# A change to a kernel

A Trainium2 kernel in Tile. Each change is traced through the code before it is run; then its result is given, and at the end why.

## The inputs

From the reference program:

~~~python
D_MODEL = 1024
BATCH = 1
SEQ = 512
DEPTH = 1
N_MEM = 256
NSA_WIDTH = D_MODEL // 2
HG_WIDTH = D_MODEL - NSA_WIDTH
NSA_HEAD_DIM = 64
NSA_HEADS = NSA_WIDTH // NSA_HEAD_DIM
NSA_KV_GROUPS = 2
NSA_HPG = NSA_HEADS // NSA_KV_GROUPS
CMP_BLOCK = 32
CMP_STRIDE = 16
CMP_HIDDEN = 256
SEL_BLOCK = 64
SEL_TOP_N = 16
WINDOW = 512
Q_BLOCK = 128
FORCE_BONUS = 1.0e4
HG_KEY_DIM = 128
HG_VAL_DIM = 128
HG_HEADS = HG_WIDTH // HG_VAL_DIM
HG_CHUNK = 64
XA_HEADS = 4
XA_HEAD_DIM = D_MODEL // XA_HEADS
MOE_GROUPS = 4
MOE_EXPERTS_PER_GROUP = 8
MOE_N_EXPERTS = MOE_GROUPS * MOE_EXPERTS_PER_GROUP
MOE_TOP_K = 2
MOE_D_FF = 512
MOE_BLOCK = 128
DEEPNORM_ALPHA = (2.0 * DEPTH) ** 0.25
DEEPNORM_BETA = (8.0 * DEPTH) ** -0.25
LN_EPS = 1e-5
RMS_EPS = 1e-6
NEG_INF = -1e30
NSA_Q_COLS = NSA_HEADS * NSA_HEAD_DIM
NSA_KV_COLS = NSA_KV_GROUPS * NSA_HEAD_DIM
NSA_GATE_COLS = NSA_HEADS * 3
HG_QF_COLS = HG_HEADS * HG_KEY_DIM
HG_IV_COLS = HG_HEADS * HG_VAL_DIM
~~~

The reference program's inputs, by name, type and shape:

~~~text
x: float32 [1, 512, 1024]
mem: float32 [1, 256, 1024]
w_in: float32 [1, 1024, 3352]
cmp_pe_k: float32 [1, 32, 64]
cmp_pe_v: float32 [1, 32, 64]
cmp_w1_k: float32 [1, 2048, 256]
cmp_w2_k: float32 [1, 256, 64]
cmp_w1_v: float32 [1, 2048, 256]
cmp_w2_v: float32 [1, 256, 64]
nsa_norm_g: float32 [1, 512]
hg_lb_logits: float32 [2, 512]
hg_norm_g: float32 [1, 128]
w_out: float32 [1, 1024, 1024]
ln1_g: float32 [1, 1024]
ln1_b: float32 [1, 1024]
xa_wq: float32 [1, 1024, 1024]
xa_wk: float32 [1, 1024, 1024]
xa_wv: float32 [1, 1024, 1024]
xa_wo: float32 [1, 1024, 1024]
ln2_g: float32 [1, 1024]
ln2_b: float32 [1, 1024]
moe_w_group: float32 [1, 1024, 4]
moe_b_group: float32 [1, 4]
moe_w_expert: float32 [1, 1024, 32]
moe_b_expert: float32 [1, 32]
moe_w_gate: float32 [1, 32, 1024, 512]
moe_w_up: float32 [1, 32, 1024, 512]
moe_w_down: float32 [1, 32, 512, 1024]
ln3_g: float32 [1, 1024]
ln3_b: float32 [1, 1024]
~~~

## The kernel

This version passes the check below. Parts that the changes do not touch are left out, as marked.

~~~python
from contextlib import ExitStack
from itertools import zip_longest
import numpy as np
import concourse.bacc as bacc
import concourse.bass as bass
import concourse.tile as tile
from concourse import mybir
from concourse.bass_utils import run_bass_kernel_spmd
F32 = mybir.dt.float32
F32R = mybir.dt.float32r
BF16 = mybir.dt.bfloat16
I32 = mybir.dt.int32
U8 = mybir.dt.uint8
AF = mybir.ActivationFunctionType
OP = mybir.AluOpType
AX = mybir.AxisListType
P = 128
S = 512
D = 1024
NT = S // P
KD = D // P
NEG = -1e30
ALPHA = 2.0 ** 0.25
LN_EPS = 1e-5
RMS_EPS = 1e-6
NE = 32
FF = 512
RING_A, RING_B, RING_C = 7, 7, 4
EARLY, FILLS = 5, (1, 1, 1, 2)
NOWHERE = 65536.0
COUNT = "an expert has 512 tokens at most"
FITS = "a block starts below the number of token-expert pairs, 1024"
def body(ctx, tc, A, out):
    nc = tc.nc
    V, SC, PO, PE, SP = nc.vector, nc.scalar, nc.gpsimd, nc.tensor, nc.sync
    const = ctx.enter_context(tc.tile_pool(name="const", bufs=1))
    lnp = ctx.enter_context(tc.tile_pool(name="lnp", bufs=4))
    psum = ctx.enter_context(tc.tile_pool(name="psum", bufs=1, space=bass.MemoryType.PSUM))
    cA = ctx.enter_context(ExitStack())
    cna = cA.enter_context(tc.tile_pool(name="cna", bufs=1))
    soft = cA.enter_context(tc.tile_pool(name="soft", bufs=2))
    strm = cA.enter_context(tc.tile_pool(name="strm", bufs=3))
    one = cA.enter_context(tc.tile_pool(name="one", bufs=1))
    res = cA.enter_context(tc.tile_pool(name="res", bufs=1))
    cR = ctx.enter_context(ExitStack())
    two = cR.enter_context(tc.tile_pool(name="two", bufs=1, side="right"))
    def slot(tag, name, shape, dt=F32):
        pool = res if tag[0] == "x" else one if tag[0] == "r" else two
        return pool.tile([P] + list(shape), dt, name=name, tag=tag)
    BANKS = {"ps": 4, "pj": 2, "ph": 2}
    turn = [0]
    def bank(name, tag=None):
        if tag is None:
            tag = ("ps", "pj", "ps", "ph", "ps", "pj", "ps", "ph")[turn[0] % 8]
            turn[0] += 1
        return psum.tile([P, 512], F32, name=name, tag=tag, bufs=BANKS[tag])
    def f(ap):
        return ap.bitcast(F32)
    def mm(o, l, r, start, stop):
        PE.matmul(o, l, r, start=start, stop=stop, skip_group_check=True)
    def mm3(o, lh, ll, rh, rl, start, stop):
        mm(o, lh, rh, start, False)
        mm(o, lh, rl, False, False)
        mm(o, ll, rh, False, stop)
    def parts(hi, lo, src, scale=None):
        if scale is None:
            SC.copy(hi, src)
            V.tensor_tensor(lo, src, f(hi), OP.subtract)
        else:
            SC.activation(hi, src, AF.Copy, scale=scale)
            V.scalar_tensor_tensor(lo, src, scale, f(hi), op0=OP.mult, op1=OP.subtract)
    SC.preload_act_table_set("natural_log_exp_and_others")
    xn = [slot(f"r{a}", f"xn{a}", [2, D]) for a in range(2)]
    for i in range(NT):
        (SP if i % 2 == 0 else SC).dma_start(xn[i // 2][:, i % 2, :], A["x"][0, i * P:(i + 1) * P, :])
    jmp = soft.tile([P, P], F32, name="jmp", tag="Pt")
    PO.iota(jmp, pattern=[[1, P]], base=0, channel_multiplier=-1, allow_small_or_imprecise_dtypes=True)
    ident = const.tile([P, P], F32, name="ident")
    V.tensor_scalar(ident, jmp, 0.0, None, op0=OP.is_equal)
    identb = cna.tile([P, P], BF16, name="identb")
    V.tensor_scalar(identb, jmp, 0.0, None, op0=OP.is_equal)
    maskb = cna.tile([P, P], BF16, name="maskb")
    V.tensor_scalar(maskb, jmp, 0.0, NEG, op0=OP.is_gt, op1=OP.mult)
    before = const.tile([P, P], BF16, name="before")
    V.tensor_scalar(before, jmp, 0.0, None, op0=OP.is_gt)
    ones = cna.tile([P, P], F32, name="ones")
    PO.memset(ones, 1.0)
    epsr = const.tile([P, 2], F32, name="epsr")
    PO.memset(epsr[:, 0:1], RMS_EPS)
    PO.memset(epsr[:, 1:2], LN_EPS)
    sm = soft.tile([48, P], F32, name="sm", tag="Pt")
# ... lines 92 to 98 left out
    def stream(todo, look=2, place={}, halves=None, in_order=0, on_dve=0):
        halves = halves or [(n, a) for n in range(len(todo)) for a in range(2)]
        raws = {}
        for n in range(len(halves) + look):
            if n < len(halves):
                t, a = halves[n]
                w = sum(s.shape[1] for s in todo[t])
                raw = cna.tile([P, 4, w], F32, name="raw", tag="raw", bufs=3)
# ... lines 107 to 111 left out
            if n >= look:
# ... lines 113 to 115 left out
                else:
                    hl = strm.tile([P, 2, 4, raw.shape[2]], F32R, name="hl", tag="hl", bufs=3)
                cp = SC.copy(hl[:, 0], raw)
                if n - look < in_order:
                    tc.keep_in_program_order(cp)
                (V if n - look < on_dve else PO).tensor_tensor(hl[:, 1], raw, f(hl[:, 0]), OP.subtract)
                yield hl
    def proj_parts(ws, rhs, outs):
        for a in range(2):
            w = next(ws)
            for c, o in enumerate(outs):
                cs = slice(c * P, (c + 1) * P)
                for k in range(4):
                    n = 4 * a + k
                    mm3(o, w[:, 0, k, cs], w[:, 1, k, cs], rhs(0, n), rhs(1, n), n == 0, n == KD - 1)
                yield
    def proj_T(ws, rhs, outs):
        for _ in proj_parts(ws, rhs, outs):
            pass
    def proj_N(ws, lhs, outs, ends=None):
        for a in range(2):
            w = next(ws)
            for i, o in enumerate(outs):
                for k in range(4):
                    n = 4 * a + k
                    mm3(o, lhs(0, n, i), lhs(1, n, i), w[:, 0, k, :], w[:, 1, k, :], n == 0 and i % 2 == 0, n == KD - 1)
                if a == 1 and ends:
                    ends(i)
    def halves_of_banks(name, n, tag=None):
        bs = [bank(name, tag) for _ in range(n // 2)]
        return bs, [bs[i // 2][:, (i % 2) * 256:(i % 2) * 256 + 256] for i in range(n)]
    def cols(c, n):
        return win[:, c:c + n]
    c0 = 1304
    CF, CQ, CI, CG = c0 + 512, c0, c0 + 1024, c0 + 1536
# ... lines 151 to 156 left out
    for i in range(NT):
        for a in range(2):
            ps = bank("pst")
            for k in range(4):
                PE.transpose(ps[:, k * P:(k + 1) * P], xn[i // 2][:, i % 2, (4 * a + k) * P:(4 * a + k + 1) * P], ident)
            ts = slice(i * P, (i + 1) * P)
            parts(xT[0][a][:, :, ts], xT[1][a][:, :, ts], ps.rearrange("p (k t) -> p k t", t=P))
    def x_rhs(r, n):
        return xT[r][n // 4][:, n % 4, :]
    def x_lhs(r, n, i):
        return xT[r][n // 4][:, n % 4, i * P:(i + 1) * P]
    CT = slot("r3", "CT", [2, 2, S])
    pk = [bank("psc") for _ in range(2)]
# ... lines 170 to 175 left out
    KK = [slot(f"k{s}", f"KK{s}", [2, 2, S], F32R) for s in range(2)]
# ... lines 177 to 184 left out
    ps = bank("pssm")
    PE.transpose(ps[:, 0:48], sm, ident[:48, :48])
    smT = cna.tile([P, 48], F32, name="smT")
# ... lines 188 to 190 left out
    lbt = cna.tile([P, 4, 4], F32, name="lbt")
# ... lines 192 to 198 left out
    lb = cna.tile([P, 2, 4], F32, name="lb")
    V.tensor_tensor(lb[:, 0, :], lbt[:, 1, :], lbt[:, 3, :], OP.mult)
    V.tensor_scalar(lb[:, 1, :], lb[:, 0, :], -1.0, 1.0, op0=OP.mult, op1=OP.add)
    lm = cna.tile([P, 8, P], U8, name="lm")
    xor = soft.tile([P, 2, P], I32, name="xor", tag="PT", bufs=3)
# ... lines 204 to 206 left out
    xf = soft.tile([P, 2, P], F32, name="xf", tag="PT", bufs=3)
# ... lines 208 to 214 left out
    QS = [slot(f"q{a}", f"QS{a}", [4, S], F32R) for a in range(2)]
# ... lines 216 to 228 left out
    VN = slot("r5", "VN", [2, NT * 256])
    CMs = VN[:, 1].rearrange("p (a c) -> p a c", a=2)
    VN = VN[:, 0].rearrange("p (i c) -> p i c", c=256)
    bs, os_ = halves_of_banks("psv", NT)
# ... lines 233 to 237 left out
    gT = soft.tile([24, S], F32, name="gT", tag="Pt")
    SC.copy(gT, pg[0:24, :])
    ps = bank("psg2")
    for i in range(NT):
        PE.transpose(ps[:, i * 24:(i + 1) * 24], gT[:, i * P:(i + 1) * P], ident[:24, :24])
    G = cna.tile([P, NT, 24], F32, name="G")
    V.tensor_scalar(G, ps[:, 0:96].rearrange("p (i c) -> p i c", c=24), -80.0, None, op0=OP.max)
    SC.activation(G, G, AF.Exp, scale=-1.0)
    V.tensor_scalar(G, G, 1.0, None, op0=OP.add)
# ... lines 247 to 270 left out
    hid = soft.tile([P, 2, 256], F32, name="hid", tag="PT", bufs=3)
# ... lines 272 to 274 left out
    V.tensor_scalar(hu, hu, 0.044715, 1.0, op0=OP.mult, op1=OP.add)
    V.tensor_tensor(hu, hu, hid, OP.mult)
    V.tensor_scalar(hu, hu, -20.0, None, op0=OP.max)
    SC.activation(hu, hu, AF.Exp, scale=-2.0 * float(np.sqrt(2.0 / np.pi)))
    V.tensor_scalar(hu, hu, 1.0, None, op0=OP.add)
    V.reciprocal(hu, hu)
    V.tensor_tensor(hid, hid, hu, OP.mult)
    ps = bank("pshT", "ph")
    for c in range(2):
        PE.transpose(ps[:, c * P:(c + 1) * P], hid[:, c * P:(c + 1) * P], ident)
    hT = spare[:, 256:512].rearrange("p (c t) -> p c t", t=P)
# ... lines 286 to 289 left out
    ps = bank("pskc", "ph")
    for c in range(2):
        mm(ps[:, 0:64], w2[0][:, c, :], hT[:, c, 0:64], c == 0, c == 1)
    KC = slot("r2", "KC", [2, 8, P], F32R)
# ... lines 294 to 298 left out
    VC = cna.tile([P, 2, 2, P], F32, name="VC")
    PO.memset(VC, 0.0)
    for g in range(2):
        ps = bank("psvc", "ph")
# ... lines 303 to 309 left out
    V.tensor_scalar(cval, cval, 0.0, None, op0=OP.is_ge)
    V.memset(cval[:, :, 31:32], 0.0)
    V.tensor_scalar(cneg, cval, -1.0, -NEG, op0=OP.add, op1=OP.mult)
    CC = slot("r3", "CC", [2, 2, S])
    ScT, PcT = CC[:, 0], CC[:, 1]
    for g in range(2):
        ps = bank("psct", "ph")
# ... lines 317 to 320 left out
    for i in range(NT):
        ps = bank("psc2", "ph")
# ... lines 323 to 325 left out
        st = soft.tile([P, 3, 8], F32, name="sct")
# ... lines 327 to 337 left out
        ps = bank("psc3", "ph")
# ... lines 339 to 343 left out
    ON = slot("x1", "ON", [4, S])
    def nsa_pair(hp, fill=None):
# ... lines 346 to 348 left out
        for b in range(2):
            for r in range(2):
                h = 2 * hp + r
                Pt = soft.tile([P, 1280], F32, name="Pt")
                st = soft.tile([P, 3, 4], F32, name="st")
# ... lines 354 to 372 left out
                PT = soft.tile([P, 1280], F32, name="PT", bufs=3)
# ... lines 374 to 394 left out
    F_ = slot("r0", "F", [4, S])
    K_ = slot("r1", "K", [4, S])
# ... lines 397 to 411 left out
    def hgrn_q():
        for c in range(2):
            pf = [bank("psq", "pj") for _ in range(2)]
            proj_T(ws, x_rhs, pf)
            for n in range(2):
                SC.copy(Q0[:, 2 * c + n], pf[n])
    HI = slot("r4", "HI", [NT, 512])
    def hgrn_i():
        for c in range(2):
            bs, os_ = halves_of_banks("psi", NT, "pj")
            proj_N(ws, x_lhs, os_)
            for n in range(2):
                SC.copy(HI[:, 2 * n:2 * n + 2, c * 256:(c + 1) * 256], bs[n].rearrange("p (i c) -> p i c", c=256))
    KL = K_
    OH = Q0
    def hgrn_head(h):
        ATT = cna.tile([P, 1280], F32, name="ATT", bufs=2)
        AD = ATT[:, 0:S].rearrange("p (a t) -> p a t", t=P)
        PO.memset(AD, 0.0)
        def level_out(n, lhs, rhs):
            ps = bank("psl", "ph")
            for a in range(4):
                ts = slice(a * P, (a + 1) * P)
                mm(ps[:, ts], lhs[:, ts], rhs[:, ts], a == 0, a == 3)
            V.copy_predicated(AD, lm[:, n, :].unsqueeze(1).to_broadcast([P, 4, P]),
                              ps.rearrange("p (a t) -> p a t", t=P))
        qu, kl, cm = QU[:, h], KL[:, h], F_[:, h]
        CM = CMs[:, h % 2]
# ... lines 440 to 453 left out
        QK = soft.tile([P, 3, P], F32, name="QK", tag="Pt")
# ... lines 455 to 459 left out
        ps = bank("psx", "ph")
# ... lines 461 to 475 left out
    QU = slot("r2", "QU", [4, S])
    def nsa(hp):
        for _ in nsa_pair(hp):
            pass
    def hgrn(*heads):
        for _ in zip_longest(*[hgrn_head(h) for h in heads]):
            pass
# ... lines 483 to 490 left out
    HG = slot("q0", "HG", [4, S])
    SG = slot("t3", "SG", [4, S])
    def gates():
        for c in range(2):
            pf = [bank("psgt", "pj") for _ in range(2)]
            yield from proj_parts(ws, x_rhs, pf)
            for n in range(2):
                V.tensor_copy(HG[:, 2 * c + n, :], pf[n])
# ... lines 499 to 502 left out
    def rms(rr, pr, n):
        SC.activation(rr, pr, AF.Ln, scale=1.0 / n, bias=epsr[:, 0:1])
        SC.activation(rr, rr, AF.Exp, scale=-0.5)
    SQ = slot("r1", "SQ", [4, S])
    RR = slot("r4", "RR", [4, S])
# ... lines 508 to 513 left out
    HH, HL, NH = (slot(f"t{r}", f"mix{r}", [4, S], F32R) for r in range(3))
    NL = slot("q1", "NL", [4, S], F32R)
    def wcols(nm):
        return [[A[nm][0][:, c * 256:(c + 1) * 256]] for c in range(4)]
    def gated():
        for h in range(0, 4, 2):
            hs = slice(h, h + 2)
            V.tensor_scalar(SG[:, hs], HG[:, hs], -43.0, None, op0=OP.max)
            SC.activation(SG[:, hs], SG[:, hs], AF.Exp, scale=-1.0)
            SC.activation(SG[:, hs], SG[:, hs], AF.Ln, bias=1.0)
            SC.activation(SG[:, hs], SG[:, hs], AF.Exp, scale=-1.0)
            V.tensor_tensor(SG[:, hs], SG[:, hs], HG[:, hs], OP.mult)
            V.tensor_tensor(OH[:, hs], OH[:, hs], SG[:, hs], OP.mult)
            SC.copy(HH[:, hs], OH[:, hs])
            V.tensor_tensor(HL[:, hs], OH[:, hs], f(HH[:, hs]), OP.subtract)
    wo_ = stream(wcols("w_out"), halves=[(0, 1), (1, 1), (0, 0), (1, 0), (2, 1), (2, 0), (3, 1), (3, 0)])
    om = {}
    def out_half(c, hi, lo, first, ends=None):
        w = next(wo_)
        if first:
            om[c] = halves_of_banks("psm", NT, ("pj", "ph", None, None)[c])[1]
        for i, o in enumerate(om[c]):
            ts = slice(i * P, (i + 1) * P)
            for k in range(4):
                mm3(o, hi[:, k, ts], lo[:, k, ts], w[:, 0, k, :], w[:, 1, k, :], first and k == 0 and i % 2 == 0,
                    not first and k == 3)
            if ends:
                ends(i)
            yield
    def fills():
        n = 0
        for _ in fill:
            n += 1
            yield
        gated()
        for _ in ws:
            pass
        for c in range(2):
            yield from out_half(c, HH, HL, True)
    fl = fills()
    def steps():
        for n in FILLS:
            for _ in range(n):
                next(fl)
            yield
# ... lines 559 to 563 left out
    for c in range(4):
        sq = soft.tile([P, S], F32, name="sq", tag="PT", bufs=3)
# ... lines 566 to 570 left out
    rr = soft.tile([P, S], F32, name="rr", tag="PT", bufs=3)
# ... lines 572 to 576 left out
    def bcast_rows(t, names):
        for n, nm in enumerate(names):
            SP.dma_start(t[:, n, :], A[nm].to_broadcast([P, D]))
        return t
    stats = {}
    def statistics(xs, i, c, key, n):
        if (key, i) not in stats:
            stats[key, i] = lnp.tile([P, 4, 6], F32, name="bst")[:, 0:n, :]
        V.bn_stats(stats[key, i][:, c, :], xs)
    def residual(xs, ps, i, c, key):
        V.scalar_tensor_tensor(xs, xs, ALPHA, ps, op0=OP.mult, op1=OP.add)
        statistics(xs, i, c, key, 4)
    def moments(i, key):
        ag = lnp.tile([P, 4], F32, name="bag")
        mean, rs = ag[:, 0:1], ag[:, 2:3]
        V.bn_aggr(ag[:, 0:2], stats[key, i].rearrange("p a b -> p (a b)"))
        V.tensor_scalar(mean, mean, -1.0, None, op0=OP.mult)
        SC.activation(rs, ag[:, 1:2], AF.Ln, bias=epsr[:, 1:2])
        SC.activation(rs, rs, AF.Exp, scale=-0.5)
        return mean, rs, ag[:, 3:4]
    def normalise(xt, mean, rs, shift, gb, spare=False):
        if spare:
            V.tensor_tensor(shift, mean, rs, OP.mult)
            SC.activation(xt, xt, AF.Identity, scale=rs, bias=shift)
            PO.tensor_tensor(xt, xt, gb[:, 0, :], OP.mult)
            PO.tensor_tensor(xt, xt, gb[:, 1, :], OP.add)
        else:
            V.scalar_tensor_tensor(xt, xt, mean, gb[:, 0, :], op0=OP.add, op1=OP.mult)
            V.scalar_tensor_tensor(xt, xt, rs, gb[:, 1, :], op0=OP.mult, op1=OP.add)
# ... lines 606 to 609 left out
    def tok(x, i):
        return x[i // 2][:, i % 2, :]
# ... lines 612 to 631 left out
    XV = [slot(f"r{r}", f"XV{r}", [2, D], F32R) for r in range(2)]
    ws = stream(wcols("xa_wv") + wcols("xa_wk") + wcols("xa_wq"))
    for c in range(4):
        bs, os_ = halves_of_banks("psxv", 2)
# ... lines 636 to 646 left out
    XK = [slot(f"k{r}", f"XK{r}", [KD, 256], F32R) for r in range(2)]
    for c in range(4):
        ps = [bank("psxk") for _ in range(2)]
# ... lines 650 to 652 left out
    XO = []
    for h in range(4):
        XQ = slot(f"q{h % 2}", "XQ", [2, 2, S], F32R)
# ... lines 656 to 659 left out
        Px = soft.tile([P, 1280], F32, name="Px", tag="Pt")[:, 0:1024].rearrange("p (i m) -> p i m", m=256)
        st = soft.tile([P, 3, 4], F32, name="st")
# ... lines 662 to 671 left out
        PXT = [soft.tile([P, 1280], F32R, name=f"PXT{r}", tag="PT", bufs=3)[:, 0:1024].rearrange("p (m t) -> p m t", t=S)
# ... lines 673 to 691 left out
    W = {}
    ringA = ctx.enter_context(tc.tile_pool(name="ringA", bufs=1, side="right", reuse_waits="tile"))
    ring = [(ringA, n) for n in range(RING_A)]
    cT = ctx.enter_context(ExitStack())
    rt = cT.enter_context(tc.tile_pool(name="rt", bufs=1, side="right", reuse_waits="tile"))
    cL = ctx.enter_context(ExitStack())
    late = cL.enter_context(tc.tile_pool(name="late", bufs=1, side="right", reuse_waits="tile"))
    sent = [0]
    def next_place(shape, name):
        pool, place = ring[sent[0] % len(ring)]
        sent[0] += 1
        return pool.tile([P] + shape, F32, name=name, tag=f"w{place}")
    def pump(n=6):
        for e, kind, hf in wsrc[sent[0]:sent[0] + n]:
            t = next_place([2, D] if kind == "d" else [4, FF], f"w{kind}")
            if kind == "d":
                src = A["moe_w_down"][0, e, hf * 256:(hf + 1) * 256, :]
            else:
                src = A["moe_w_gate" if kind == "g" else "moe_w_up"][0, e, hf * 512:(hf + 1) * 512, :]
            SP.dma_start(t, src.rearrange("(k p) c -> p k c", p=P))
            W[e, kind, hf] = t
    def more(ctx, name, places):
        assert sent[0] == len(ring)
        pool = ctx.enter_context(tc.tile_pool(name=name, bufs=1, reuse_waits="tile"))
        ring.extend((pool, len(ring) + n) for n in range(places))
        pump(places)
    scratch = late.tile([P, 1012], F32, name="scratch")
# ... lines 719 to 724 left out
    gbt = late.tile([P, 4, P], F32, name="gbt", tag="x2T", bufs=2)[0:16, 0, :]
    for n, nm in enumerate(("ln2_g", "ln2_b")):
        SP.dma_start(gbt[8 * n:8 * n + 8, :], A[nm].rearrange("o (k p) -> (o k) p", p=P))
    ps = bank("psgb", "ph")
    PE.transpose(ps[:, 0:16], gbt, ident[:16, :16])
    gcol, sums = scratch[:, 324:340], scratch[:, 340:412]
    V.tensor_copy(gcol, ps[:, 0:16])
    for n in (1, 0):
        t = wr if n == 0 else scratch[:, 412:700].rearrange("p (k c) -> p k c", c=36)
        V.tensor_tensor(t, wr, gcol[:, 8 * n:8 * n + 8].unsqueeze(2).to_broadcast([P, 8, 36]), OP.mult)
        V.tensor_reduce(sums[:, 36 * (1 - n):36 * (2 - n)], t.rearrange("p k c -> p c k"), AX.X, OP.add)
    ps = bank("pssum", "ph")
    mm(ps[:, 0:72], ones, sums, True, True)
    V.tensor_copy(sums, ps[:, 0:72])
    V.tensor_tensor(br, br, sums[:, 0:36], OP.add)
    onesb = rt.tile([P, P], BF16, name="onesb")
# ... lines 741 to 745 left out
    def o_lhs(r, n, i):
        return XO[n // 2][:, r, n % 2, i * P:(i + 1) * P]
    for c in range(2):
        bs, os_ = halves_of_banks("psm", NT)
        cs = slice(c * 256, (c + 1) * 256)
        proj_N(ws, o_lhs, os_, lambda i: residual(tok(x2, i)[:, cs], os_[i], i, c, 2))
    w4 = [next(ws) for _ in range(4)]
# ... lines 753 to 755 left out
    x2d = ctx.enter_context(tc.tile_pool(name="x2d", bufs=1, space=bass.MemoryType.DRAM)).tile([S, D], F32, name="x2d")
    pslg = bank("pslg", "ph")
    def logits(i, a):
        xt = late.tile([P, 4, P], F32, name="x2T", bufs=2)
        ps = bank("psxt", "pj")
        for k in range(4):
            PE.transpose(ps[:, k * P:(k + 1) * P], tok(x2, i)[:, (4 * a + k) * P:(4 * a + k + 1) * P], ident)
        SC.copy(xt, ps.rearrange("p (k t) -> p k t", t=P))
        for k in range(4):
            mm(pslg[:, i * 36:i * 36 + 36], xt[:, k, :], wr[:, 4 * a + k, :], a == 0 and i == 0 and k == 0, a == 1 and k == 3)
    for i in range(NT):
        logits(i, 0)
    for i in range(NT):
        ps = bank("psm", "ps")
        for c in range(2):
            for k in range(KD):
                w = w4[2 * c + k // 4]
                mm3(ps[:, c * 256:(c + 1) * 256], o_lhs(0, k, i), o_lhs(1, k, i), w[:, 0, k % 4, :], w[:, 1, k % 4, :],
                    c == 0 and k == 0, c == 1 and k == KD - 1)
        for c in range(2):
            residual(tok(x2, i)[:, (2 + c) * 256:(3 + c) * 256], ps[:, c * 256:(c + 1) * 256], i, 2 + c, 2)
# ... lines 777 to 780 left out
        V.scalar_tensor_tensor(lg, lg, rs, br, op0=OP.mult, op1=OP.add)
# ... lines 782 to 788 left out
class Router:
    def __init__(self, nc, pool, scratch):
        self.nc = nc
        used = [0]
        def t(n, shape, dt=F32):
            return pool.tile([P] + shape, dt, name=n, bufs=1)
        def s(n):
            used[0] += n
            return scratch[:, used[0] - n:used[0]]
        self.io = s(32)
        nc.gpsimd.iota(self.io, pattern=[[1, 32]], base=0, channel_multiplier=0, allow_small_or_imprecise_dtypes=True)
        self.ion = {}
        for n in (4, 32):
# ... lines 802 to 806 left out
        self.lg = t("lg", [NT, 36])
        self.oh = t("oh", [2, NT, 32])
        self.asg, self.below = (t(n, [NT, 32], BF16) for n in ("asg", "below"))
        self.gm, self.m1, self.m2 = (t(n, [NT]) for n in ("gm", "m1", "m2"))
    def __call__(self, i0, i1):
        V, s, k = self.nc.vector, slice(i0, i1), i1 - i0
        def bc(ap, n):
            return ap[:, s].unsqueeze(2).to_broadcast([P, k, n])
        def row(ap, n):
            return ap.unsqueeze(1).to_broadcast([P, k, n])
        def first(vals, mx, n, oh, after=None):
            t = self.tmp[:, s, 0:n]
            V.tensor_tensor(t, vals, bc(mx, n), OP.is_equal)
            V.scalar_tensor_tensor(t, t, -float(n), row(self.io[:, 0:n], n), op0=OP.mult, op1=OP.add)
            V.tensor_reduce(self.idx[:, s], t, AX.X, OP.min)
            V.tensor_tensor(oh[:, s], row(self.ion[n], n), bc(self.idx, n), OP.is_equal)
            if after is not None:
                V.tensor_tensor(after, row(self.ion[n], n), bc(self.idx, n), OP.is_gt)
        gl, el, em = self.lg[:, s, 0:4], self.lg[:, s, 4:36], self.em[:, s]
        V.tensor_reduce(self.gm[:, s], gl, AX.X, OP.max)
        first(gl, self.gm, 4, self.ohg)
        V.tensor_scalar(self.ohg[:, s], self.ohg[:, s], -1.0, -NEG, op0=OP.add, op1=OP.mult)
        V.tensor_tensor(em.rearrange("p i (g e) -> p i g e", e=8), el.rearrange("p i (g e) -> p i g e", e=8),
                        self.ohg[:, s].unsqueeze(3).to_broadcast([P, k, 4, 8]), OP.add)
        V.tensor_reduce(self.m1[:, s], em, AX.X, OP.max)
        oh1, oh2 = self.oh[:, 0], self.oh[:, 1]
        first(em, self.m1, 32, oh1, self.b1[:, s])
        V.scalar_tensor_tensor(em, oh1[:, s], 3.0 * NEG, em, op0=OP.mult, op1=OP.add)
        V.tensor_reduce(self.m2[:, s], em, AX.X, OP.max)
        first(em, self.m2, 32, oh2, self.b2[:, s])
        V.tensor_tensor(self.asg[:, s], oh1[:, s], oh2[:, s], OP.add)
        V.tensor_tensor(self.below[:, s], self.b1[:, s], self.b2[:, s], OP.add)
def moe(ctx, tc, A, out, x2, x2d, env):
    nc = tc.nc
    V, SC, PO, PE, SP = nc.vector, nc.scalar, nc.gpsimd, nc.tensor, nc.sync
    bank, ident, before, onesb, f = (env[k] for k in ("bank", "ident", "before", "onesb", "f"))
    tok, mm, pump, W, route, epsr = (env[k] for k in ("tok", "mm", "pump", "W", "route", "epsr"))
    env["more"](ctx, "ringB", RING_B)
    mc = ctx.enter_context(tc.tile_pool(name="mc", bufs=1, reuse_waits="tile"))
    XG = mc.tile([P, KD, 1088], F32, name="XG")
    regs = mc.tile([1, 5, 32], I32, name="regs")
    row = mc.tile([P, 2, NT], I32, name="row")
    cnt = mc.tile([P, 2, 32], F32, name="cnt")
    to = mc.tile([64, NE], I32, name="to")
    base = mc.tile([P, 8], F32, name="base")
    weight = mc.tile([P, 2, NT], F32, name="weight")
    ms = ctx.enter_context(tc.tile_pool(name="ms", bufs=1, reuse_waits="tile"))
    cG = ExitStack()
    gp = cG.enter_context(tc.tile_pool(name="gp", bufs=1, reuse_waits="tile"))
    c128 = gp.tile([P, 9], F32, name="c128")
    PO.iota(c128, pattern=[[P, 9]], base=0, channel_multiplier=0, allow_small_or_imprecise_dtypes=True)
    ios = gp.tile([P, P], BF16, name="ios")
    PO.iota(ios, pattern=[[1, P]], base=0, channel_multiplier=0, allow_small_or_imprecise_dtypes=True)
    tid = gp.tile([P, NT, 2], BF16, name="tid")
    PO.iota(tid[:, :, 0], pattern=[[0, NT]], base=0, channel_multiplier=1, allow_small_or_imprecise_dtypes=True)
    PO.iota(tid[:, :, 1], pattern=[[P, NT]], base=0, channel_multiplier=0, allow_small_or_imprecise_dtypes=True)
    PO.memset(XG[:, :, 1024:1088], 0.0)
    oh, asg = route.oh, route.asg
    psr = bank("psr", "ph")
    for i in range(NT):
        o = psr[:, i * 32:(i + 1) * 32]
        for j in range(i):
            mm(o, onesb, asg[:, j, :], False, False)
        mm(o, before, asg[:, i, :], i == 0, False)
        for j in range(NT):
            mm(o, onesb, route.below[:, j, :], False, False)
    for c, t in ((128, asg), (160, route.below)):
        for j in range(NT):
            mm(psr[:, c:c + 32], onesb, t[:, j, :], False, c == 160 and j == NT - 1)
    pos = gp.tile([P, 2, NT, 32], F32, name="pos")
    d = gp.tile([P, 2, NT], F32, name="d")
    V.tensor_tensor(pos, oh, psr[:, 0:128].rearrange("p (i e) -> p i e", e=32).unsqueeze(1).to_broadcast([P, 2, NT, 32]), OP.mult)
    V.tensor_reduce(d, pos, AX.X, OP.add)
    ge = gp.tile([P, 9, 2 * NT], F32, name="ge")
    V.tensor_tensor(ge, d.rearrange("p n i -> p (n i)").unsqueeze(1).to_broadcast([P, 9, 2 * NT]),
                    c128.unsqueeze(2).to_broadcast([P, 9, 2 * NT]), OP.is_ge)
    sl = gp.tile([P, 2 * NT], F32, name="sl")
    V.tensor_reduce(sl, ge[:, 1:9].rearrange("p c n -> p n c"), AX.X, OP.add)
    V.scalar_tensor_tensor(sl, sl, -128.0, d.rearrange("p n i -> p (n i)"), op0=OP.mult, op1=OP.add)
    V.tensor_tensor(ge[:, 0:8], ge[:, 0:8], ge[:, 1:9], OP.subtract)
    ohs = gp.tile([P, 2 * NT, P], BF16, name="ohs")
    tc_ = gp.tile([P, 2 * NT, 8, 2], BF16, name="tc")
    ps = bank("psid", "ph")
    for n in range(2):
        r = slice(n * NT, n * NT + NT)
        V.tensor_tensor(tc_[:, r], ge[:, 0:8, r].rearrange("p c i -> p i c").unsqueeze(3).to_broadcast([P, NT, 8, 2]),
                        tid.unsqueeze(2).to_broadcast([P, NT, 8, 2]), OP.mult)
# ... lines 894 to 896 left out
    idx = gp.tile([P, 8], I32, name="idx")
    t2 = gp.tile([P, 8, 2], F32, name="t2")
# ... lines 899 to 901 left out
    for c in range(8):
        xg = gp.tile([P, D], F32, name="xg", bufs=6)
        PO.indirect_dma_start(out=xg, out_offset=None, in_=x2d, in_offset=bass.IndirectOffsetOnAxis(ap=idx[:, c:c + 1], axis=0))
        xgs.append(xg)
    V.tensor_copy(cnt, psr[:, 128:192].rearrange("p (a e) -> p a e", e=32))
    count_blocks(V, gp, regs, cnt)
    for c, xg in enumerate(xgs):
        for a in range(2):
            ps = bank("psgt", ("ps", "pj")[a])
            for k in range(4):
                PE.transpose(ps[:, k * P:(k + 1) * P], xg[:, (4 * a + k) * P:(4 * a + k + 1) * P], ident)
            (SC.copy if a else V.tensor_copy)(XG[:, 4 * a:4 * a + 4, c * P:(c + 1) * P],
                                              ps.rearrange("p (k t) -> p k t", t=P))
    bi = gp.tile([P, 8], I32, name="bi")
    PO.iota(bi, pattern=[[64, 8]], base=0, channel_multiplier=1)
    V.tensor_copy(base, bi)
    tf = gp.tile([64, 2, NE], F32, name="tf")
    V.tensor_scalar(tf[:, 0], cnt[0:64, 0], base[0:64, 0:1], NOWHERE, op0=OP.is_le, op1=OP.mult)
    V.tensor_scalar(tf[:, 1], cnt[0:64, 1], base[0:64, 0:1], None, op0=OP.add)
    V.tensor_tensor(to, tf[:, 0], tf[:, 1], OP.add)
    V.tensor_copy(row, d)
    def bc(ap, n):
        return ap.unsqueeze(2).to_broadcast([P, NT, n])
    gs, gw, ex = (gp.tile([P, NT], F32, name=f"r{n}") for n in range(3))
    w1, w2 = weight[:, 0], weight[:, 1]
# ... lines 927 to 933 left out
    V.tensor_scalar(w1, ex, 1.0, None, op0=OP.add)
# ... lines 935 to 940 left out
    yd = ctx.enter_context(tc.tile_pool(name="yd", bufs=1, space=bass.MemoryType.DRAM)).tile([2 * S, D], F32, name="yd")
    scattered = []
    def scatter(Y, idx):
        t = PO.indirect_dma_start(out=yd, out_offset=bass.IndirectOffsetOnAxis(ap=idx, axis=0), in_=Y, in_offset=None,
                                  bounds_check=2 * S - 1, oob_is_err=False)
        for o in scattered:
            tc.declare_no_dep(t.ins, o, reason="rows of other slots")
        scattered.append(t.ins)
    def gate_up(e, xe, hs, M):
        if M == P:
            gate, up = bank("psg", "pj"), bank("psu", "pj")
            for kind, ps in (("g", gate), ("u", up)):
                for k in range(KD):
                    mm(ps, xe[:, k, :], W[e, kind, k // 4][:, k % 4, :], k == 0, k == KD - 1)
        else:
            w = 1024 * M // P
            C = [slice(q * M, q * M + M) for q in range(P // M)]
            ps = bank("psgu", "pj")
            for c in range(0, w, 256):
                for k in range(KD):
                    for q, r in enumerate(C):
                        kind, o = ("gu"[q // 2], (q % 2) * 256) if M == 32 else ("gu"[c // 256], q * 256)
                        mm(ps[r, c:c + 256], xe[:, k, 0:M], W[e, kind, k // 4][:, k % 4, o:o + 256], k == 0 and c == 0,
                           k == KD - 1 and c == w - 256)
            gate, up = (ps[0:64, 0:256], ps[64:P, 0:256]) if M == 32 else (ps[:, 0:256], ps[:, 256:512])
            hs = hs[P - 2 * M:P, 0:256]
        SC.activation(hs, gate, AF.Silu)
        V.tensor_tensor(hs, hs, up, OP.mult)
    def down(e, hs, hT, Y, idx, M):
        pt = bank("psht", "ph")
        if M == P:
            for c in range(4):
                PE.transpose(pt[:, c * P:(c + 1) * P], hs[:, c * P:(c + 1) * P], ident)
            V.tensor_copy(hT[:, 0:512], pt)
            for h in range(2):
                ps = bank("psy", "ps")
                hh = slice(h * 512, h * 512 + 512)
                for c in range(4):
                    mm(ps, hT[:, c * P:(c + 1) * P], W[e, "d", c // 2][:, c % 2, hh], c == 0, c == 3)
                (V.tensor_copy if h else SC.copy)(Y[:, hh], ps)
        else:
            w = 1024 * M // P
            o = P - 2 * M
            for j in range(2):
                PE.transpose(pt[:, j * 2 * M:(j + 1) * 2 * M], hs[o:P, j * P:(j + 1) * P], ident[o:P, o:P])
            hT = hT[:, 0:256].rearrange("p (j s) -> p j s", j=2)[:, :, 0:2 * M]
            V.tensor_copy(hT, pt[:, 0:4 * M].rearrange("p (j s) -> p j s", s=2 * M))
            ps = bank("psy", "ph")
            for c in range(4):
                for q in range(P // M):
                    r = slice(q * M, q * M + M)
                    mm(ps[r, 0:w], hT[:, c % 2, (c // 2) * M:(c // 2) * M + M],
                       W[e, "d", c // 2][:, c % 2, q * w:(q + 1) * w], c == 0, c == 3)
            for q in range(P // M):
                SC.copy(Y[0:M, q * w:(q + 1) * w], ps[q * M:q * M + M, 0:w])
        scatter(Y[0:M, :], idx[0:M, :])
    def results():
        return ms.tile([P, D], F32, name="Y", bufs=3)
    def reg(n, e, top, **kw):
        return nc.values_load(regs[0:1, n, e:e + 1], min_val=0, max_val=top, skip_runtime_bounds_check_because=FITS, **kw)
    def at(off, n):
        if isinstance(off, int):
            return slice(off, off + n)
        return bass.ds(nc.s_assert_within(off, 0, 1088 - n, skip_runtime_bounds_check_because=FITS), n)
    def rows(e, b):
        bs = ms.tile([P, 2], F32, name="bs")
        if isinstance(b, int):
            V.tensor_copy(bs[:, 0:1], base[:, 2 * b + 1:2 * b + 2])
        else:
            b = nc.s_assert_within(b + b + 1, 1, 7, skip_runtime_bounds_check_because=COUNT)
            V.tensor_copy(bs[:, 0:1], base[:, bass.ds(b, 1)])
        V.tensor_tensor(bs[:, 1:2], cnt[:, 0, e:e + 1], bs[:, 0:1], OP.is_le)
        V.tensor_tensor(bs[:, 0:1], cnt[:, 1, e:e + 1], bs[:, 0:1], OP.add)
        idx = ms.tile([P, 1], I32, name="idx", bufs=4)
        V.scalar_tensor_tensor(idx, bs[:, 1:2], NOWHERE, bs[:, 0:1], op0=OP.mult, op1=OP.add)
        return idx
    def gather(xe, off, n):
        V.tensor_copy(xe[:, :, 0:n], XG[:, :, at(off, n)])
        return xe
    def dve_reg(n, e, top):
        return reg(n, e, top, engines=[mybir.EngineType.DVE])
    def gather_by_size(n, xe, off):
        with tc.If(n > 1) as large:
            gather(xe, off, P)
        with large.Else():
            gather(xe, off, 64)
    def first_later(e, n):
        xe = ms.tile([P, KD, P], F32, name="ox")
        with tc.If(n > 0):
            gather_by_size(n, xe, dve_reg(0, e, 1024) + 64)
        return xe
    def later_blocks(e, last, xe):
        with tc.If(last > 0):
            full = reg(1, e, 3)
            hs = ms.tile([P, 512], F32, name="oh")
            y = ms.tile([P, D], F32, name="oy")
            hT = xe.rearrange("p k t -> p (k t)")
            def block(b, M):
                gate_up(e, xe, hs, M)
                down(e, hs, hT, y, rows(e, b), M)
            def last_block(b):
                with tc.If(last > 1) as large:
                    block(b, P)
                with large.Else():
                    block(b, 64)
            with tc.If(full > 0) as long:
                off = dve_reg(0, e, 1024)
                with tc.For_i(0, full) as b:
                    gather(xe, off + (b * 128 + 64), P)
                    block(b, P)
                gather_by_size(last, xe, off + (full * 128 + 64))
                last_block(full)
            with long.Else():
                last_block(0)
    def by_size(n, do, *args):
        with tc.If(n > 0) as large:
            do(*args, 64)
        with large.Else():
            do(*args, 32)
    def slots(off):
        xe = ms.tile([P, KD, 64], F32, name="xe")
        return gather(xe, off, 64)
    xe = slots(0)
    for e in range(NE):
        more32, last, alone = reg(3, e, 1), reg(2, e, 2), dve_reg(4, e, 2)
        off = dve_reg(0, e + 1, 1024) if e < NE - 1 else None
        hs, hT = (ms.tile([P, 256], F32, name=t) for t in ("hs", "hT"))
        ox = first_later(e, alone)
        by_size(more32, gate_up, e, xe, hs)
        later_blocks(e, last, ox)
        pump(4)
        if off is not None:
            xe = slots(off)
        if e % 2 == 0:
            Y = results()
        r = e % 2 * 64
        args = e, hs, hT, Y[r:r + 64, :], to[:, e:e + 1]
        if e < NE - 1:
            by_size(more32, down, *args)
            pump(2)
    place = env["next_place"]
    x3 = [place([2, D], "x3") for _ in range(2)]
    gb3 = place([2, D], "gb3")
    g3, b3 = gb3[:, 0, :], gb3[:, 1, :]
    line = place([2, D], "line")[0:1]
    one = place([P], "one")[0:1]
    root = ms.tile([P, 1], F32, name="root")
    for n, nm in enumerate(("ln3_g", "ln3_b")):
        SP.dma_start(line[:, n, :], A[nm])
    for i in range(NT - 1):
        SP.dma_start(tok(x3, i), x2d[i * P:(i + 1) * P, :])
    V.memset(one, 1.0)
    def last_down(*args):
        down(*args)
        behind = tc.keep_in_program_order
        behind(PO.dma_start(tok(x3, NT - 1), x2d[(NT - 1) * P:NT * P, :]))
        behind(SC.activation(root, epsr[:, 1:2], AF.Sqrt))
        for n in range(2):
            for h in range(2):
                ps = bank("psgb3", "ps")
                hh = slice(h * 512, h * 512 + 512)
                behind(PE.matmul(ps, one, line[:, n, hh], start=True, stop=True))
                behind(V.tensor_copy(gb3[:, n, hh], ps))
        for i in range(NT):
            behind(SC.activation(tok(x3, i), tok(x3, i), AF.Copy, scale=ALPHA))
    by_size(more32, last_down, *args)
    yg = [place([2, D], "yg") for _ in range(NT)]
    for i in range(NT):
        for n in range(2):
            PO.indirect_dma_start(out=yg[i][:, n, :], out_offset=None, in_=yd,
                                  in_offset=bass.IndirectOffsetOnAxis(ap=row[:, n, i:i + 1], axis=0))
    for i in range(NT):
        xt = tok(x3, i)
        st = ms.tile([P, 4], F32, name="st", bufs=4)
# ... lines 1115 to 1119 left out
        SC.activation(rs, rs, AF.Sqrt, scale=1.0 / D, bias=epsr[:, 1:2])
        if i < 2:
# ... lines 1122 to 1125 left out
            if i == 0:
                PO.tensor_tensor(xt, xt, b3, OP.add)
                SP.dma_start(out[0, i * P:(i + 1) * P, :], xt)
        else:
            V.scalar_tensor_tensor(xt, xt, mean, g3, op0=OP.add, op1=OP.mult)
            V.reciprocal(rs, rs)
            for h in range(2):
                hh = slice(h * 512, h * 512 + 512)
                V.scalar_tensor_tensor(xt[:, hh], xt[:, hh], rs, b3[:, hh], op0=OP.mult, op1=OP.add)
                SP.dma_start(out[0, i * P:(i + 1) * P, hh], xt[:, hh])
    xt = tok(x3, 1)
    tc.keep_in_program_order(V.tensor_tensor(xt, xt, b3, OP.add))
    tc.keep_in_program_order(SC.dma_start(out[0, P:2 * P, :], xt))
def count_blocks(V, pool, regs, cnt):
    c, first = cnt[0:1, 0], cnt[0:1, 1]
    V.tensor_copy(regs[:, 0, :], first)
    ov = pool.tile([1, 6, 32], F32, name="ov")
    full, last, more32, alone, left, many = (ov[:, n] for n in range(6))
    V.tensor_scalar(full, c, 192.5, None, op0=OP.is_ge)
    for n in (320, 448):
        V.scalar_tensor_tensor(full, c, n + 0.5, full, op0=OP.is_ge, op1=OP.add)
    V.scalar_tensor_tensor(left, full, -128.0, c, op0=OP.mult, op1=OP.add)
    V.tensor_scalar(last, left, 64.5, None, op0=OP.is_ge)
    V.scalar_tensor_tensor(last, left, 128.5, last, op0=OP.is_ge, op1=OP.add)
    V.tensor_scalar(more32, c, 32.5, None, op0=OP.is_ge)
    V.tensor_scalar(many, c, 192.5, None, op0=OP.is_lt)
    V.tensor_tensor(alone, last, many, OP.mult)
    for n, o in enumerate((full, last, more32, alone)):
        V.tensor_copy(regs[:, 1 + n, :], o)
ARGS = ["x", "mem", "w_in", "cmp_pe_k", "cmp_pe_v", "cmp_w1_k", "cmp_w2_k", "cmp_w1_v", "cmp_w2_v", "nsa_norm_g",
        "hg_lb_logits", "hg_norm_g", "w_out", "ln1_g", "ln1_b", "xa_wq", "xa_wk", "xa_wv", "xa_wo", "ln2_g", "ln2_b",
        "moe_w_group", "moe_b_group", "moe_w_expert", "moe_b_expert", "moe_w_gate", "moe_w_up", "moe_w_down",
        "ln3_g", "ln3_b"]
def build(nc, shapes):
    aps = {n: nc.dram_tensor(f"in_{n}_dram", shapes[n], F32, kind="ExternalInput").ap() for n in ARGS}
    o = nc.dram_tensor("out_0_dram", (1, S, D), F32, kind="ExternalOutput").ap()
    with tile.TileContext(nc) as tc, ExitStack() as ctx:
        pass
        body(ctx, tc, aps, o)
def kernel(**inputs):
    arrays = {n: np.ascontiguousarray(inputs[n]) for n in ARGS}
    nc = bacc.Bacc("TRN2", target_bir_lowering=False, num_devices=1)
    build(nc, {n: a.shape for n, a in arrays.items()})
    r = run_bass_kernel_spmd(nc, [{f"in_{n}_dram": a for n, a in arrays.items()}], core_ids=[0])
    return r.results[0]["out_0_dram"]
~~~

## The check

Each version is built for the chip and then run in the instruction-level simulator with its race detector on. The run must end, and the outputs must be finite and agree with the reference within bounds. A version can fail by a data race, a semaphore race, a deadlock, NaN or inf, wrong values, a read of memory that it has not written, or a refusal by the build. The simulator fills memory that was never written with NaN and refuses most reads of bytes that still belong to an earlier tile. Tile gives a tile its slot at its first write; tiles of one tag take their slots in the order in which the code first writes them, while other ready work may be reordered; a deadlock over slots is found when the kernel is built.

## Change 1, to the kernel above

~~~diff
--- before.py
+++ after.py
@@ -28,7 +28,6 @@
 RING_A, RING_B, RING_C = 7, 7, 4
 EARLY, FILLS = 5, (1, 1, 1, 2)
 NOWHERE = 65536.0
-COUNT = "an expert has 512 tokens at most"
 FITS = "a block starts below the number of token-expert pairs, 1024"
 def body(ctx, tc, A, out):
     nc = tc.nc
@@ -844,7 +843,7 @@
     env["more"](ctx, "ringB", RING_B)
     mc = ctx.enter_context(tc.tile_pool(name="mc", bufs=1, reuse_waits="tile"))
     XG = mc.tile([P, KD, 1088], F32, name="XG")
-    regs = mc.tile([1, 5, 32], I32, name="regs")
+    regs = mc.tile([1, 2, 32], I32, name="regs")
     row = mc.tile([P, 2, NT], I32, name="row")
     cnt = mc.tile([P, 2, 32], F32, name="cnt")
     to = mc.tile([64, NE], I32, name="to")
@@ -904,7 +903,8 @@
         PO.indirect_dma_start(out=xg, out_offset=None, in_=x2d, in_offset=bass.IndirectOffsetOnAxis(ap=idx[:, c:c + 1], axis=0))
         xgs.append(xg)
     V.tensor_copy(cnt, psr[:, 128:192].rearrange("p (a e) -> p a e", e=32))
-    count_blocks(V, gp, regs, cnt)
+    V.tensor_copy(regs[:, 0, :], cnt[0:1, 1])
+    V.tensor_copy(regs[:, 1, :], cnt[0:1, 0])
     for c, xg in enumerate(xgs):
         for a in range(2):
             ps = bank("psgt", ("ps", "pj")[a])
@@ -953,17 +953,14 @@
                 for k in range(KD):
                     mm(ps, xe[:, k, :], W[e, kind, k // 4][:, k % 4, :], k == 0, k == KD - 1)
         else:
-            w = 1024 * M // P
-            C = [slice(q * M, q * M + M) for q in range(P // M)]
             ps = bank("psgu", "pj")
-            for c in range(0, w, 256):
+            for c, kind in enumerate("gu"):
                 for k in range(KD):
-                    for q, r in enumerate(C):
-                        kind, o = ("gu"[q // 2], (q % 2) * 256) if M == 32 else ("gu"[c // 256], q * 256)
-                        mm(ps[r, c:c + 256], xe[:, k, 0:M], W[e, kind, k // 4][:, k % 4, o:o + 256], k == 0 and c == 0,
-                           k == KD - 1 and c == w - 256)
-            gate, up = (ps[0:64, 0:256], ps[64:P, 0:256]) if M == 32 else (ps[:, 0:256], ps[:, 256:512])
-            hs = hs[P - 2 * M:P, 0:256]
+                    for q in range(2):
+                        mm(ps[q * 64:q * 64 + 64, c * 256:c * 256 + 256], xe[:, k, 0:64],
+                           W[e, kind, k // 4][:, k % 4, q * 256:q * 256 + 256], k == 0 and c == 0, k == KD - 1 and c == 1)
+            gate, up = ps[:, 0:256], ps[:, 256:512]
+            hs = hs[:, 0:256]
         SC.activation(hs, gate, AF.Silu)
         V.tensor_tensor(hs, hs, up, OP.mult)
     def down(e, hs, hT, Y, idx, M):
@@ -979,23 +976,21 @@
                     mm(ps, hT[:, c * P:(c + 1) * P], W[e, "d", c // 2][:, c % 2, hh], c == 0, c == 3)
                 (V.tensor_copy if h else SC.copy)(Y[:, hh], ps)
         else:
-            w = 1024 * M // P
-            o = P - 2 * M
             for j in range(2):
-                PE.transpose(pt[:, j * 2 * M:(j + 1) * 2 * M], hs[o:P, j * P:(j + 1) * P], ident[o:P, o:P])
-            hT = hT[:, 0:256].rearrange("p (j s) -> p j s", j=2)[:, :, 0:2 * M]
-            V.tensor_copy(hT, pt[:, 0:4 * M].rearrange("p (j s) -> p j s", s=2 * M))
-            ps = bank("psy", "ph")
+                PE.transpose(pt[:, j * P:(j + 1) * P], hs[:, j * P:(j + 1) * P], ident)
+            hT = hT[:, 0:256].rearrange("p (j s) -> p j s", j=2)
+            V.tensor_copy(hT, pt[:, 0:256].rearrange("p (j s) -> p j s", j=2))
+            ps = bank("psy", "ps")
             for c in range(4):
-                for q in range(P // M):
-                    r = slice(q * M, q * M + M)
-                    mm(ps[r, 0:w], hT[:, c % 2, (c // 2) * M:(c // 2) * M + M],
-                       W[e, "d", c // 2][:, c % 2, q * w:(q + 1) * w], c == 0, c == 3)
-            for q in range(P // M):
-                SC.copy(Y[0:M, q * w:(q + 1) * w], ps[q * M:q * M + M, 0:w])
+                for q in range(2):
+                    mm(ps[q * 64:q * 64 + 64, :], hT[:, c % 2, (c // 2) * 64:(c // 2) * 64 + 64],
+                       W[e, "d", c // 2][:, c % 2, q * 512:q * 512 + 512], c == 0, c == 3)
+            for q in range(2):
+                SC.copy(Y[0:64, q * 512:q * 512 + 512], ps[q * 64:q * 64 + 64, :])
         scatter(Y[0:M, :], idx[0:M, :])
     def results():
         return ms.tile([P, D], F32, name="Y", bufs=3)
+    COMPUTE = [mybir.EngineType.PE, mybir.EngineType.DVE, mybir.EngineType.Activation, mybir.EngineType.Pool]
     def reg(n, e, top, **kw):
         return nc.values_load(regs[0:1, n, e:e + 1], min_val=0, max_val=top, skip_runtime_bounds_check_because=FITS, **kw)
     def at(off, n):
@@ -1004,13 +999,9 @@
         return bass.ds(nc.s_assert_within(off, 0, 1088 - n, skip_runtime_bounds_check_because=FITS), n)
     def rows(e, b):
         bs = ms.tile([P, 2], F32, name="bs")
-        if isinstance(b, int):
-            V.tensor_copy(bs[:, 0:1], base[:, 2 * b + 1:2 * b + 2])
-        else:
-            b = nc.s_assert_within(b + b + 1, 1, 7, skip_runtime_bounds_check_because=COUNT)
-            V.tensor_copy(bs[:, 0:1], base[:, bass.ds(b, 1)])
-        V.tensor_tensor(bs[:, 1:2], cnt[:, 0, e:e + 1], bs[:, 0:1], OP.is_le)
-        V.tensor_tensor(bs[:, 0:1], cnt[:, 1, e:e + 1], bs[:, 0:1], OP.add)
+        first = base[:, 2 * b + 1:2 * b + 2]
+        V.tensor_tensor(bs[:, 1:2], cnt[:, 0, e:e + 1], first, OP.is_le)
+        V.tensor_tensor(bs[:, 0:1], cnt[:, 1, e:e + 1], first, OP.add)
         idx = ms.tile([P, 1], I32, name="idx", bufs=4)
         V.scalar_tensor_tensor(idx, bs[:, 1:2], NOWHERE, bs[:, 0:1], op0=OP.mult, op1=OP.add)
         return idx
@@ -1019,64 +1010,48 @@
         return xe
     def dve_reg(n, e, top):
         return reg(n, e, top, engines=[mybir.EngineType.DVE])
-    def gather_by_size(n, xe, off):
-        with tc.If(n > 1) as large:
-            gather(xe, off, P)
-        with large.Else():
-            gather(xe, off, 64)
-    def first_later(e, n):
-        xe = ms.tile([P, KD, P], F32, name="ox")
-        with tc.If(n > 0):
-            gather_by_size(n, xe, dve_reg(0, e, 1024) + 64)
-        return xe
-    def later_blocks(e, last, xe):
-        with tc.If(last > 0):
-            full = reg(1, e, 3)
-            hs = ms.tile([P, 512], F32, name="oh")
-            y = ms.tile([P, D], F32, name="oy")
+    def later_blocks(e, n, b=0, tiles=None):
+        first = 64 + 128 * b
+        with tc.If(n > first, preferred_fallthrough_block=False):
+            if tiles is None:
+                tiles = (ms.tile([P, KD, P], F32, name="ox"), ms.tile([P, 512], F32, name="oh"),
+                         ms.tile([P, D], F32, name="oy"))
+            xe, hs, y = tiles
             hT = xe.rearrange("p k t -> p (k t)")
-            def block(b, M):
+            def block(M):
+                gather(xe, dve_reg(0, e, 1024) + first, M)
                 gate_up(e, xe, hs, M)
                 down(e, hs, hT, y, rows(e, b), M)
-            def last_block(b):
-                with tc.If(last > 1) as large:
-                    block(b, P)
+            if first + 64 < S:
+                with tc.If(n > first + 64) as large:
+                    block(P)
+                    later_blocks(e, n, b + 1, tiles)
                 with large.Else():
-                    block(b, 64)
-            with tc.If(full > 0) as long:
-                off = dve_reg(0, e, 1024)
-                with tc.For_i(0, full) as b:
-                    gather(xe, off + (b * 128 + 64), P)
-                    block(b, P)
-                gather_by_size(last, xe, off + (full * 128 + 64))
-                last_block(full)
-            with long.Else():
-                last_block(0)
-    def by_size(n, do, *args):
-        with tc.If(n > 0) as large:
-            do(*args, 64)
-        with large.Else():
-            do(*args, 32)
+                    block(64)
+            else:
+                block(64)
     def slots(off):
         xe = ms.tile([P, KD, 64], F32, name="xe")
         return gather(xe, off, 64)
     xe = slots(0)
+    count = reg(1, 0, S, engines=COMPUTE)
     for e in range(NE):
-        more32, last, alone = reg(3, e, 1), reg(2, e, 2), dve_reg(4, e, 2)
-        off = dve_reg(0, e + 1, 1024) if e < NE - 1 else None
+        n = count
+        if e < NE - 1:
+            off = dve_reg(0, e + 1, 1024)
+            count = reg(1, e + 1, S, engines=COMPUTE)
         hs, hT = (ms.tile([P, 256], F32, name=t) for t in ("hs", "hT"))
-        ox = first_later(e, alone)
-        by_size(more32, gate_up, e, xe, hs)
-        later_blocks(e, last, ox)
+        gate_up(e, xe, hs, 64)
+        if e < NE - 1:
+            xe = slots(off)
+        later_blocks(e, n)
         pump(4)
-        if off is not None:
-            xe = slots(off)
         if e % 2 == 0:
             Y = results()
         r = e % 2 * 64
         args = e, hs, hT, Y[r:r + 64, :], to[:, e:e + 1]
         if e < NE - 1:
-            by_size(more32, down, *args)
+            down(*args, 64)
             pump(2)
     place = env["next_place"]
     x3 = [place([2, D], "x3") for _ in range(2)]
@@ -1103,7 +1078,7 @@
                 behind(V.tensor_copy(gb3[:, n, hh], ps))
         for i in range(NT):
             behind(SC.activation(tok(x3, i), tok(x3, i), AF.Copy, scale=ALPHA))
-    by_size(more32, last_down, *args)
+    last_down(*args, 64)
     yg = [place([2, D], "yg") for _ in range(NT)]
     for i in range(NT):
         for n in range(2):
@@ -1136,22 +1111,6 @@
     xt = tok(x3, 1)
     tc.keep_in_program_order(V.tensor_tensor(xt, xt, b3, OP.add))
     tc.keep_in_program_order(SC.dma_start(out[0, P:2 * P, :], xt))
-def count_blocks(V, pool, regs, cnt):
-    c, first = cnt[0:1, 0], cnt[0:1, 1]
-    V.tensor_copy(regs[:, 0, :], first)
-    ov = pool.tile([1, 6, 32], F32, name="ov")
-    full, last, more32, alone, left, many = (ov[:, n] for n in range(6))
-    V.tensor_scalar(full, c, 192.5, None, op0=OP.is_ge)
-    for n in (320, 448):
-        V.scalar_tensor_tensor(full, c, n + 0.5, full, op0=OP.is_ge, op1=OP.add)
-    V.scalar_tensor_tensor(left, full, -128.0, c, op0=OP.mult, op1=OP.add)
-    V.tensor_scalar(last, left, 64.5, None, op0=OP.is_ge)
-    V.scalar_tensor_tensor(last, left, 128.5, last, op0=OP.is_ge, op1=OP.add)
-    V.tensor_scalar(more32, c, 32.5, None, op0=OP.is_ge)
-    V.tensor_scalar(many, c, 192.5, None, op0=OP.is_lt)
-    V.tensor_tensor(alone, last, many, OP.mult)
-    for n, o in enumerate((full, last, more32, alone)):
-        V.tensor_copy(regs[:, 1 + n, :], o)
 ARGS = ["x", "mem", "w_in", "cmp_pe_k", "cmp_pe_v", "cmp_w1_k", "cmp_w2_k", "cmp_w1_v", "cmp_w2_v", "nsa_norm_g",
         "hg_lb_logits", "hg_norm_g", "w_out", "ln1_g", "ln1_b", "xa_wq", "xa_wk", "xa_wv", "xa_wo", "ln2_g", "ln2_b",
         "moe_w_group", "moe_b_group", "moe_w_expert", "moe_b_expert", "moe_w_gate", "moe_w_up", "moe_w_down",
~~~

### Trace

1. Hunks in order.
- `COUNT` removed; its only use was in `rows`.
- `regs` shrinks to `[1, 2, 32]` I32.
- `count_blocks` replaced by two VectorE copies: row 0 gets `cnt[0:1, 1]` (first slot), row 1 gets `cnt[0:1, 0]` (count).
- `gate_up`: the small branch is fixed at M = 64, bank tag "pj".
- `down`: the small branch is fixed at M = 64; `psy` moves from tag "ph" to "ps".
- `COMPUTE` added: PE, DVE, Activation, Pool, without SP.
- `rows`: static `b`, reads `base` directly.
- `gather_by_size`, `first_later`, `by_size` and `For_i` removed; `later_blocks` becomes nested `If`s on the count; `ox` is allocated inside the `If`; `slots(off)` and `later_blocks` move before `pump(4)`.
- `last_down` is called outside any `If`.
- `count_blocks` deleted.

2. Registers. `V.tensor_copy(cnt, psr[:, 128:192]...)` writes `cnt` first. Columns 128:160 sum `asg` (counts) and 160:192 sum `below` (first slots). `reg(1, e, S)` reads counts, bounded by 512 because a token picks an expert at most once. `dve_reg(0, ...)` reads first slots. Both rows are written before any load, and no index above 1 remains.

3. `gate_up` at 64. Old code with M = 64: w = 512, c in {0, 256}, kind `"gu"[c // 256]`, o = q·256, `hs[0:P, 0:256]`. The new loop yields the same slices: c = 0, q = 1 gives `ps[64:128, 0:256]` from gate columns 256:512. Does a start flag wipe another group? `k == 0 and c == 0` sets it for q = 0 (partitions 0–63) and q = 1 (64–127). The Trainium skill, "PSUM — Partial Sum Buffer", states that `first_mm` clears the bits over the bank in the quadrants written only, so these two are independent. The c = 1 groups find clear bits at k = 0 and overwrite columns 256:512, then add. The sums are right.

4. `down` at 64. `hs[:, j*128:(j+1)*128]` transposed puts feature q·256 + j·128 + i on partition i, column j·128 + q·64 + s. For c = 3: `hT[:, 1, 64:128]` holds features 384 + i, and `W[e, "d", 1][:, 1]` holds rows 256 + 128 + p. They match; c = 0 gives features 0–127 against rows 0–127. The output `ps[q*64:q*64+64, :]` is 512 fp32 columns, one bank, started at c == 0 per quadrant pair. Tag "ps" has 4 banks and each `psy` is evacuated by the two `SC.copy` lines. `Y[0:64]` of the slice `Y[r:r+64]` is fully written before `scatter`.

5. Experts with 32 tokens or fewer now run 64 rows. Are the extra rows defined? `slots` copies `XG[:, :, off:off+64]`, off ≤ 1024. Columns 0:1024 come from the transposes and 1024:1088 from `PO.memset`. Row p ≥ count gets `NOWHERE` added in `to`, and `bounds_check=2 * S - 1, oob_is_err=False` drops it. `to` has 64 partitions, enough for `idx[0:64]`.

6. Block coverage, slots relative to the first.
- n = 50: `n > 64` false, only the first block.
- n = 100: b = 0, first = 64, `n > 128` false, `block(64)` covers 64–127.
- n = 150: `block(P)` covers 64–191; b = 1 tests `n > 192`, false.
- n = 300: 64–191, then b = 1 with `n > 256` true covers 192–319; b = 2 tests `n > 320`, false.
- n = 512: b = 2 covers 320–447; b = 3 has first = 448, `448 + 64 < 512` false, so `block(64)` covers 448–511 and the recursion ends.
`rows` reads `base[:, 2b+1]` = 64 + 128b + p, equal to `first` + p, with column 7 at b = 3. No slot is skipped or scattered twice.

7. Gather bounds. `at` asserts off + first ≤ 1088 − M. With M = 128, n > first + 64 and off + n ≤ 1024 give off + first < 960. With M = 64, n > first gives off + first < 1024. Both hold at run time.

8. `xe = slots(off)` moved ahead of `later_blocks`. Does the block of expert e see the next expert's slots? `xe, hs, y = tiles` binds local names inside `later_blocks`, and the gather there uses `dve_reg(0, e, 1024)`. The single "xe" slot is last read by `gate_up(e, xe, hs, 64)`, the line before, so its release waits on nothing later. `down` reads `hs`, not `xe`.

9. Tags across the `If`. The outer `hs`, `hT` are tags "hs", "hT"; the inner ones are "ox", "oh", "oy", so the live outer `hs` blocks nothing. Inner `ox` is written by `gather` inside each `block` before `gate_up` reads it. With M = 64 only `xe[:, :, 0:64]` is written and only that is read; as `hT`, flat columns 0:256 are written by the copy from `pt` before their matmuls. On a second block, `gather` rewrites `ox` after the earlier `hT` reads, same tile, so it is tracked. `oy` is rewritten after the earlier scatter's read, likewise on one tile. The tiles are allocated in the outer `If` and first written in nested ones; every path writes before it reads. "bs" (1 slot) and "idx" (4) are consumed within their block. No bank is held across an `If`: the outer `psgu` is read by Silu and the multiply before `later_blocks`.

10. Weight ring. `W[e, ...]` is last read for gate and up inside `later_blocks`, which still precedes `pump(4)`; the down halves are last read by `down`, before `pump(2)`. The sequence of `next_place` calls is unchanged.

11. Condition without SP. The old `last` was loaded with no `engines` argument; the new `n` is missing on SP. The `If` bodies hold PE, DVE, Activation and Pool instructions only: the scatter is issued by `PO`, and `pump` lies outside. The old `first_later` branched on `alone`, a DVE-only value, over a DVE-only body, which shows a condition on a subset of engines building. Four engines with nesting to seven `If` levels (two for each of b = 0, 1, 2, one for b = 3) is new. Whether SP's waits on weight slots stay consistent over a skipped branch, and what `preferred_fallthrough_block` accepts, the Trainium skill does not say; nothing printed contradicts either. Live registers stay few: two counts, `off`, one inner offset.

12. Removed `by_size` blocks and their waits. `gate_up`, `down` and `last_down` become plain code, ordered by tile dependencies. The write-after-write between scatters is waived by `declare_no_dep`, sound since step 6 gives each slot one writer. The gathers from `yd` into `yg` still follow every scatter through the tracked `yd` tile. In `last_down`, `psy` holds one "ps" bank while four `psgb3` tiles rotate through four banks; `psy` is freed by `SC.copy`, which needs nothing marked `behind`. No cycle forms. `x3`, `gb3`, `line` take ring places as before, and their first writes follow code order; the end of `moe` is partly left out and is not judged.

13. Weighing. Indices, PSUM flags, bounds and first writes close on printed lines. The riskiest new access is the run-time gather `XG[:, :, at(off + first, 128)]`, closed by `tc.If(n > first + 64)` with the memset of 1024:1088. What remains is only possible: a build refusal or hang from the nested `If`s without SP, then an ordering gap at skipped branches. The forecast is a pass.

Verdict before the run: it passes the check (chance of passing: 77 in 100).

### Result

The version passed the check.

## Why change 1 passed

A near version deadlocked:

~~~text
DeadlockException: Deadlock detected!
Tile ox_5555 (needed by I-5554, BassTileConditionalBlock from kernel.py::1015) is waiting for a slot of tag 'ox' (without tag= or offset=, a tile's tag is its name) of pool 'ms' (bufs=1); all of that tag's slots are held by ox_5500.
If the tiles on a line above must be live at the same time, raise bufs= for their tag or give some of them another tag.
  line 1126, in kernel: build(nc, {n: a.shape for n, a in arrays.items()})
  line 1120, in build: with tile.TileContext(nc) as tc, ExitStack() as ctx:
~~~

From that version to this one:

~~~diff
--- before.py
+++ after.py
@@ -1011,10 +1011,11 @@
     def dve_reg(n, e, top):
         return reg(n, e, top, engines=[mybir.EngineType.DVE])
-    def later_blocks(e, n, b=0):
+    def later_blocks(e, n, b=0, tiles=None):
         first = 64 + 128 * b
         with tc.If(n > first, preferred_fallthrough_block=False):
-            xe = ms.tile([P, KD, P], F32, name="ox")
-            hs = ms.tile([P, 512], F32, name="oh")
-            y = ms.tile([P, D], F32, name="oy")
+            if tiles is None:
+                tiles = (ms.tile([P, KD, P], F32, name="ox"), ms.tile([P, 512], F32, name="oh"),
+                         ms.tile([P, D], F32, name="oy"))
+            xe, hs, y = tiles
             hT = xe.rearrange("p k t -> p (k t)")
             def block(M):
@@ -1025,5 +1026,5 @@
                 with tc.If(n > first + 64) as large:
                     block(P)
-                    later_blocks(e, n, b + 1)
+                    later_blocks(e, n, b + 1, tiles)
                 with large.Else():
                     block(64)
~~~

The easiest place to break was the recursion of `later_blocks` inside its own `tc.If`. Pool `ms` has `bufs=1`, so tag "ox" has one slot. The near version called `ms.tile([P, KD, P], F32, name="ox")` at every level. The message names the outcome at build: `ox_5555`, needed by the `BassTileConditionalBlock` I-5554, waits for the slot that `ox_5500` holds. These are likely the tiles of two nested levels of one expert; the message does not name the levels.

The rule comes from the message: tiles of one tag that are live together need as many slots. The outer level's tile is used in both arms of the inner `tc.If`, which is scheduled as one unit, so it is likely not freed while the next level, inside one of those arms, asks for the slot. "oh" and "oy" have the same pattern (not run).

This version allocates only under `if tiles is None:` and passes `tiles` down in `later_blocks(e, n, b + 1, tiles)`. All four levels, b = 0 to 3, share one tile per tag, and each rewrite is a tracked dependency on that tile. The passing kernel was protected the same way: one "ox" per expert from `first_later`, one "oh" and "oy" above `For_i`. The simulator pass settles nothing about the chip.

The trace in hindsight. One detail of step 1 is false: `later_blocks` already stood before `pump(4)`, as step 10 says, and only `slots(off)` moved before it. Step 9 decided it: it saw the second block rewriting "same tile", allocated once in the outer `If`, but it did not ask what a second allocation per level would do to a one-slot tag, the risk the near version shows. Steps 6 and 7 recount correctly, as do the seven `If` levels. Step 11 rested on an analogy with `first_later`; the result settles that the build accepts `preferred_fallthrough_block` and a condition without SP, and that the run ends on these inputs. Step 12 left the unprinted end of `moe` unjudged. Whether levels b = 1 to 3 were executed is not shown.

To carry over. When a loop becomes a recursion of nested `tc.If` blocks, check for each tag allocated inside the recursion that an inner level does not request a slot an enclosing level still holds; count live tiles per tag against `bufs`.
